# A change to a kernel

A Trainium2 kernel in raw Bass. Each change is traced through the code before it is run; then its result is given, and at the end why.

## The inputs

From the reference program:

~~~python
D_MODEL = 1024
BATCH = 1
SEQ = 256
DEPTH = 2
CHUNK = 64
N_MIXERS = 2
N_SSD_LAYERS = (DEPTH + 1) // 2
N_ATTN_LAYERS = DEPTH // 2
EPS = 1e-6
SSD_EXPAND = 2
SSD_D_INNER = SSD_EXPAND * D_MODEL
SSD_HEAD_DIM = 64
SSD_HEADS = SSD_D_INNER // SSD_HEAD_DIM
SSD_GROUPS = 4
SSD_HEADS_PER_GROUP = SSD_HEADS // SSD_GROUPS
SSD_STATE = 128
SSD_CONV = 4
SSD_CONV_CH = SSD_D_INNER + 2 * SSD_GROUPS * SSD_STATE
SSD_IN = SSD_D_INNER + SSD_CONV_CH + SSD_HEADS
ATTN_HEADS = 8
ATTN_HEAD_DIM = D_MODEL // ATTN_HEADS // 2
ATTN_V_DIM = 2 * ATTN_HEAD_DIM
ATTN_IN = 3 * D_MODEL
ROPE_THETA = 500000.0
ROPE_DIM = ATTN_HEAD_DIM // 4
Q_BLOCK = 128
D_FF = 2816
FFN_CONV = 3
HEAD_DIM = 64
MOBA_HEADS = D_MODEL // (2 * HEAD_DIM)
NSA_HEADS = D_MODEL // (2 * HEAD_DIM)
NSA_KV_GROUPS = 2
NSA_HPG = NSA_HEADS // NSA_KV_GROUPS
MOBA_BLOCK = 256
MOBA_TOPK = 3
CMP_LEN = 32
CMP_STRIDE = 16
SLC_BLOCK = 64
SLC_TOPN = 16
WINDOW = 512
Q_CHUNK = 128
RMS_EPS = 1e-6
NEG = -1e9
def setup_inputs(seed=0):
    out = dict(first_inputs(seed))
    for name, value in second_inputs(seed + 1).items():
        if name != "x":
            out[name + "_2"] = value
    return out
def setup_inputs(seed=0):
    import zlib
    import numpy as np
    out = dict(_drawn_inputs(seed))
    spreads = {}
    factors = {'ssd_conv_b': 3.223,
     'attn_q_norm_g': 3.396,
     'attn_k_norm_g': 3.476,
     'attn_lk1': 3.623,
     'attn_lq2': 2.825,
     'attn_lk2': 5.681,
     'attn_subln_g': 3.458,
     'ffn_conv_b': 4.284,
     'b_ada_2': 3.351,
     'pe_k_2': 25.615,
     'pe_v_2': 3.009}
    for name, (base, spread) in spreads.items():
        noise = np.random.default_rng([zlib.crc32(name.encode()), seed]).standard_normal(out[name].shape)
        drawn = base * np.exp(spread * noise) if base else spread * noise
        out[name] = __import__('jax').numpy.asarray(drawn.astype(out[name].dtype))
    for name, factor in factors.items():
        out[name] = (out[name] * factor).astype(out[name].dtype)
    return out
~~~

## The kernel

This version passes the check below. Parts that the changes do not touch are left out, as marked.

~~~python
from contextlib import ExitStack
import math
import numpy as np
import concourse.bass as bass
from concourse import mybir
F32 = mybir.dt.float32
F32R = mybir.dt.float32r
I32 = mybir.dt.int32
ALU = mybir.AluOpType
ACT = mybir.ActivationFunctionType
AX = mybir.AxisListType
P = 128
S = 256
# ... lines 14 to 17 left out
DEPTH = 2
# ... lines 19 to 58 left out
for _name, _n in (("ident", P), ("ones", P), ("block_ones", P), ("rope_perm", P), ("inv_freq", 1),
                  ("chunk_mask", S), ("causal_far", P), ("cmp_bias", TT * H_HEADS * CMP_T), ("cmp_ok", TT * CMP_T)):
    _const(_name, _n)
NCONSTS = CONSTS["_n"]
def constants():
# ... lines 64 to 69 left out
    put("ones", np.ones((P, P)))
# ... lines 71 to 119 left out
def core_steps():
    steps = {at: [(what, 2 * n), (what, 2 * n + 1)] for at, what, n in CORE_FILL}
    for at, (g, behind) in GROUP_SUM_AT.items():
        steps[at].insert(behind, ("sum", g))
    return steps
CORE_STEPS = core_steps()
OUT_FROM = min(at for at, what, _ in CORE_FILL if what == "out")
SILU_AT = {5: 1, 14: 2, 23: 3}
OUT_IN_CORE = sum(what == "out" for _, what, _ in CORE_FILL)
# ... lines 129 to 148 left out
QZ_ORDER = [0, 1, 2, 3, 16, 17, 18, 19] + [i for _, what, i in H_FILL if what == "qz"]
# ... lines 150 to 153 left out
def weight_chunks():
    plan = [("w_dt", 0, 1, KD * P)]
    plan += [("w_ssd_in", m // 2, 2, KD * P) for m in IN_ORDER[0::2]]
    for _, what, n in CORE_FILL:
# ... lines 158 to 180 left out
UNITS = [(c, part) for c, (_, _, n, _) in enumerate(CHUNKS) for part in range(n)]
def raw_counts():
    counts, slots = [], [0] * RAW_SLOTS
    for c, (name, _, units, _) in enumerate(CHUNKS):
# ... lines 185 to 188 left out
LAST_UNIT = {c: u for u, (c, _) in enumerate(UNITS)}
UNIT_OF = {(CHUNKS[c][0], 2 * CHUNKS[c][1] + part): u for u, (c, part) in enumerate(UNITS)}
N_MIX0, N_FFN0, N_MIX1, N_FFN1, N_HYB0, N_HYB1 = range(6)
# ... lines 192 to 194 left out
OPERAND_SETS = [(N_MIX0, True), (N_FFN0, False), (N_FFN0, True), (N_MIX1, False), (N_FFN1, False), (N_FFN1, True),
# ... lines 196 to 198 left out
LAST_HYBRID = DEPTH - 1
# ... lines 200 to 215 left out
    for layer in range(DEPTH):
# ... lines 217 to 239 left out
def ring_order():
    yield "banks", range(8)
    yield ("sum", N_MIX0), ("rstd", 2 * N_MIX0 + 1)
# ... lines 243 to 255 left out
    for h in range(SSD_HEADS):
# ... lines 257 to 263 left out
        for what, n in CORE_STEPS.get(h, ()):
# ... lines 265 to 268 left out
            if what == "sum":
# ... lines 270 to 274 left out
    def ffn(layer, n):
        for m in range(2 * FF_TILES):
            yield (("up", layer, m), lay_count("ups", layer, m + 1) if m < FIRST_UP else lay_count("ftap", layer, 2 * (m + 1)),
                   m + 1 if 3 <= m < FIRST_UP else None)
            if m == 2:
                yield ("sum", n), ("rstd", 2 * n + 1)
# ... lines 281 to 285 left out
    for i in range(len(ATTN_ITEMS) + 1):
        if i == 3:
            yield ("sum", N_MIX1), ("rstd", 2 * N_MIX1 + 1)
# ... lines 289 to 304 left out
    for layer in range(DEPTH):
        yield "banks", range(8) if layer == 0 else (3, 6, 7, 2, 4, 5, 0, 1)
        for n, (what, m) in enumerate(FIRST_H):
            if n == 3:
                yield ("sum", N_HYB0 + layer), ("rstd", 2 * (N_HYB0 + layer) + 1)
# ... lines 310 to 326 left out
        for _, what, i in H_FILL:
# ... lines 328 to 351 left out
def build_program(nc, d):
    ctx = ExitStack()
    with ctx:
# ... lines 355 to 362 left out
        consts_sb = sb("consts_sb", [P, NCONSTS])
        xT = sb("xT", [P, KD * S])
# ... lines 365 to 374 left out
        ones = sb("ones", [P, P])
# ... lines 376 to 380 left out
        bank = [ctx.enter_context(nc.psum_tensor(f"bank{i}", [P, 512], F32)) for i in range(8)]
        RING = ring_plan()
        def lay(name, layer, n):
            name, count = lay_count(name, layer, n)
            return sem(name), count
# ... lines 386 to 388 left out
        def con(name, at=0, n=None, rows=P):
            o, size = CONSTS[name]
            n = size if n is None else n
            return consts_sb[0:rows, o + at:o + at + n]
        def tile(buf, k, a=0, b=S):
            return buf[:, k * S + a:k * S + b]
        def operand(k, a=0, b=S):
            return h_hi[:, k * HS + a:k * HS + b]
        class Region:
# ... lines 398 to 404 left out
            def slots(self, count, n):
                return [self.get(n) for _ in range(count)]
# ... lines 407 to 476 left out
        def before_last(count, name):
            return UNIT_OF[name, count - 1] + LEAD - 1
        def sum_count(n, who):
            return sum(len(added(t, who)) for t in NORM_ADDS[0:n + 1])
# ... lines 481 to 506 left out
        def tensor_program():
            pe = nc.tensor
            def mm(out, lhsT, rhs, start, stop):
                return pe.matmul(out, lhsT, rhs, start=start, stop=stop, skip_group_check=True)
            def ring(key):
                at, before = RING[key]
                if before is not None:
                    pe.wait_ge(sem(before[0]), before[1])
                return bank[at]
            def accumulators(name):
                for signal, count in RING[name]:
                    pe.wait_ge(sem(signal), count)
            def project(us, outs, made=None, freed=None, width=S):
                for k in range(KD):
                    for u, out in zip(us, outs):
                        wh, wl = hi_of(u)[:, k * P:(k + 1) * P], lo_of(u)[:, k * P:(k + 1) * P]
                        if k == 0:
                            pe.wait_ge(sem("whi"), u + 1)
                        if made is not None:
                            pe.wait_ge(sem("hhi"), operands(*made, k))
                        mm(out[:, 0:width], wh, operand(k, 0, width), k == 0, False)
                        if made is not None:
                            pe.wait_ge(sem("hlo"), operands(*made, k))
                        mm(out[:, 0:S], wh, tile(h_lo, k), False, False)
                        if k == 0:
                            pe.wait_ge(sem("wlo"), u + 1)
                        last = mm(out[:, 0:width], wl, operand(k, 0, width), False, k == KD - 1)
                        if k == KD - 1:
                            last.then_inc(sem("unit"), 1)
                        elif freed:
                            last.then_inc(sem(freed), 1)
            def project_rows(u, outs, width, one_bank=False):
                for part in range(2):
                    pe.wait_ge(sem("whi"), u + part + 1)
                    pe.wait_ge(sem("wlo"), u + part + 1)
                    for tt in range(TT):
                        for k in range(KD // 2):
                            kk = part * KD // 2 + k
                            wh, wl = (w(u + part)[:, k * width:(k + 1) * width] for w in (hi_of, lo_of))
                            ah, al = operand(kk, tt * P, (tt + 1) * P), tile(h_lo, kk, tt * P, (tt + 1) * P)
                            mm(outs[tt], ah, wh, kk == 0 and not (one_bank and tt), False)
                            mm(outs[tt], ah, wl, False, False)
                            last = mm(outs[tt], al, wh, False, kk == KD - 1)
                    last.then_inc(sem("unit"), 1)
            def out_product(m, u, slot, first, last, acc):
                out = bank[acc[m // 2]][:, (m % 2) * S:(m % 2 + 1) * S]
                wh, wl = hi_of(u)[:, m * P:(m + 1) * P], lo_of(u)[:, m * P:(m + 1) * P]
                mm(out, wh, tile(g_hi, slot), first and m % 2 == 0, False)
                mm(out, wh, tile(g_lo, slot), False, False)
                return mm(out, wl, tile(g_hi, slot), False, last)
            def out_wait(u, g):
                pe.wait_ge(sem("whi"), u + 1)
                pe.wait_ge(sem("wlo"), u + 1)
                pe.wait_ge(sem("ghi"), g + 1)
                pe.wait_ge(sem("glo"), g + 1)
            def out_step(u, g, slot, first, acc=(4, 5, 6, 7)):
                out_wait(u, g)
                for m in range(KD):
                    t = out_product(m, u, slot, first, False, acc)
                t.then_inc(sem("unit"), 1)
            def out_finish(us, gs, slots, acc=(4, 5, 6, 7)):
                for u, g in zip(us, gs):
                    out_wait(u, g)
                for m in range(KD):
                    for u, slot in zip(us, slots):
                        t = out_product(m, u, slot, False, u == us[-1], acc)
                    if m == KD - 1:
                        t.then_inc(sem("unit"), len(us))
                    elif m % 2:
                        t.then_inc(sem("outbank"), 1)
            def norm_sum(n):
                takers = NORM_ADDS[n]
                bk = ring(("sum", n))
                b = bk[:, 0:S]
                left = [("sumP", sum_count(n, "G"), takers.find("G")), ("sumV", sum_count(n, "V"), takers.find("V"))]
                left += [("sq", KD * n + m + 1, m) for m, w in enumerate(takers) if w == "-"]
                left = [x for x in left if x[2] >= 0]
                buf = sq
                if n == N_MIX0:
                    pe.wait_ge(sem("ones"), 1)
                for i, (name, count, m) in enumerate(left):
                    pe.wait_ge(sem(name), count)
                    t = mm(b, ones[:, :], tile(buf, m), i == 0, i == len(left) - 1)
                    if n == N_MIX1:
# ... lines 591 to 598 stand in the diff
                    project([UNIT_OF["w_ssd_in", m]], [ring(("in", m))[:, 0:S]])
                    if m == 3:
                        b = ring("turn")
                        pe.wait_ge(sem("consts"), 16)
                        pe.wait_ge(sem("dt"), 16)
                        for i in range(5):
                            t = pe.transpose(b[:, i * hT:(i + 1) * hT], stack[:, i * P:(i + 1) * P],
                                             con("ident", 0, hT, hT))
                        t.then_inc(sem("turn"), 1)
                    if m == SCAN_FROM:
                        open_group(0)
                        for h in range(AHEAD):
                            decays(h)
            def open_group(g):
                b = ring(("cb", g))
                bg, cg = tile(b_sb, g), tile(c_sb, g)
                pe.wait_ge(sem("silu"), BC_TILES + GT * (g + 1))
                mm(b[:, 0:S], bg[:, 0:P], cg, True, True)
                mm(b[:, S:S + P], bg[:, P:S], cg[:, P:S], False, True).then_inc(sem("cbm"), 1)
                for tt in range(TT):
                    b = ring(("xt", g, tt))
                    for j in range(GT):
                        t = pe.transpose(b[:, j * P:(j + 1) * P], tile(xs_sb, g * GT + j, tt * P, (tt + 1) * P), ident)
                    t.then_inc(sem("xtm"), 1)
            def decays(h):
                b = ring(("dec", h))
                oneh = sel[:, h:h + 1].to_broadcast([2 * hT, P])
                if h == 0:
                    pe.wait_ge(sem("consts_r"), 2)
                    pe.wait_ge(sem("dta"), 4)
                    pe.wait_ge(sem("dt"), 17)
                mm(b[:, 0:S], oneh, acs_parts[:, :], True, True).then_inc(sem("dec"), 1)
            def pair_y(k):
                g, i = divmod(2 * k, GROUP_HEADS)
                b = ring(("y", k))
                xt = xt_slot[g % 2]
                if i == 0:
                    pe.wait_ge(sem("xt"), TT * (g + 1))
                pe.wait_ge(sem("mt"), 2 * (2 * k + 2))
                for part, cols, keys in ((0, slice(0, S), slice(0, S)), (1, slice(P, S), slice(S, S + P))):
                    for half in range(2):
                        mt = head_slot[(2 * k + half) % HEAD_SLOTS]
                        c0 = part * GT * P + (i + half) * SSD_P
                        t = mm(b[half * SSD_P:(half + 1) * SSD_P, cols], xt[:, c0:c0 + SSD_P], mt[:, keys], part == 0, part == 1)
                        if part:
                            t.then_inc(sem("yh"), 1)
            def group_sum(g):
                b = ring(("gsum", g))[:, 0:S]
                pe.wait_ge(sem("gadd"), (GT - 1) * (g + 1))
                mm(b, ones[:, :], tile(xs_sb, g * GT), True, True).then_inc(sem("gsum"), 1)
            def ssd_scan():
                for h in range(SSD_HEADS):
                    g, i = divmod(h, GROUP_HEADS)
                    if i == GROUP_HEADS - AHEAD - 1 and g + 1 < SSD_GROUPS:
                        open_group(g + 1)
                    if h + AHEAD < SSD_HEADS:
                        decays(h + AHEAD)
                    for what, k in CORE_STEPS.get(h, ()):
                        if what == "z":
                            m = CONV_TILES + k
                            project([UNIT_OF["w_ssd_in", m]], [ring(("in", m))[:, 0:S]])
                        elif what == "out":
                            if k == 0:
                                accumulators("ssd")
                            out_step(UNIT_OF["w_ssd_out", k], k, k % GU_SLOTS, k == 0)
                        else:
                            group_sum(k)
                    if h % 2:
                        pair_y(h // 2)
                for n in OUT_REST[:-1]:
                    for k in (2 * n, 2 * n + 1):
                        out_step(UNIT_OF["w_ssd_out", k], k, k % GU_SLOTS, k == 0)
                    if n == OUT_REST[0]:
                        group_sum(SSD_GROUPS - 1)
                ks = (XS_TILES - 2, XS_TILES - 1)
                out_finish([UNIT_OF["w_ssd_out", k] for k in ks], ks, [k % GU_SLOTS for k in ks])
            def ffn(layer, n):
                g0 = OPERAND0[f"ffn{layer}"]
                def up(m):
                    return UNIT_OF[f"w_up{layer}", m]
# ... lines 679 to 691 left out
            def attn_items(first, last):
                u0, v0 = UNIT_OF["w_attn_in", 0], UNIT_OF["w_attn_v", 0]
                for i in range(first, last):
                    if i < len(ATTN_ITEMS):
                        what, m = ATTN_ITEMS[i]
                        if i == 0:
                            ms = [m for _, m in ATTN_ITEMS[0:3]]
# ... lines 699 to 705 left out
                    for n in heads:
                        b = ring(("heads", n))[:, 0:S]
                        pe.wait_ge(sem("qsq"), n + 1)
                        mm(b, con("block_ones"), qk_sq[n % 6], True, True).then_inc(sem("headm"), 1)
                    for n in turns:
                        b = ring(("rot", n))[:, 0:S]
                        pe.wait_ge(sem("qn"), n + 1)
                        mm(b, con("rope_perm"), tile(q_sb if QK[n] < KD else k_sb, QK[n] % KD), True,
                           True).then_inc(sem("rotm"), 1)
            def attn_core():
                def scores(h):
# ... lines 717 to 719 left out
                    for qb in range(TT):
                        for c in range(2):
                            rows = slice(c * HD, (c + 1) * HD)
                            t = mm(bank[c][:, qb * P:qb * P + (qb + 1) * P], q_sb[rows, h * S + qb * P:h * S + (qb + 1) * P],
# ... lines 724 to 732 left out
                def values(h):
# ... lines 734 to 737 left out
                    mm(bank[3][:, 0:S], v_sb[:, h * P:(h + 1) * P], a_p[h % 2][:, 0:S], True, False)
                    mm(bank[3][:, P:S], v_sb[:, D + h * P:D + (h + 1) * P], a_p[h % 2][:, S:S + P], False,
                       True).then_inc(sem("aval"), 1)
                def mean_square(h):
                    pe.wait_ge(sem("aosq"), h + 1)
                    mm(bank[3][:, S:2 * S], ones[:, :], o_sq[h % 2], True, True).then_inc(sem("aosum"), 1)
# ... lines 744 to 784 left out
            def hybrid_projections(layer):
# ... lines 786 to 796 left out
                for i in range(2):
# ... lines 798 to 800 left out
                    for j in range(CMP_PAIRS):
                        rhs = slab3(i)[:, :, 2 * j:2 * j + (CMP_T - 1) * CMP_STRIDE + 1:CMP_STRIDE]
                        at = (i * CMP_PAIRS + j) * HD
                        t = mm(b[0:HD, 0:3 * CMP_T].rearrange("p (g t) -> p g t", g=3), ck[:, at:at + HD], rhs,
# ... lines 805 to 810 left out
                for c in range(2):
                    b = ring(("co", layer, c))
                    pe.wait_ge(*lay("gelu", layer, c + 1))
                    for g in range(2):
                        gx = gel[0:HD, c * 64 + g * 32:c * 64 + g * 32 + CMP_T]
                        if c == 0:
                            for half in range(2):
                                t = mm(b[half * HD:(half + 1) * HD, g * 32:g * 32 + CMP_T], ck2[0:HD, 0:HD], gx, g == 0, True)
                        else:
                            t = mm(b[0:CMP_T, g * HD:(g + 1) * HD], gx, ck2[0:HD, HD:2 * HD], g == 0, True)
                    t.then_inc(sem("com"), 1)
                q_tiles((17,))
                for qb in range(TT):
# ... lines 824 to 827 left out
                    for m in range(H_HEADS // 2):
                        t = mm(b[:, m * 2 * CMP_W:(m + 1) * 2 * CMP_W], qn_sb[:, m * S + qb * P:m * S + (qb + 1) * P],
# ... lines 830 to 832 left out
            def hybrid_core(layer):
                def scores(n):
# ... lines 835 to 839 left out
                    if qb is None:
                        pe.wait_ge(*lay("qz", layer, max(QZ_COUNT[4 + pair], QZ_COUNT[8 + pair])))
                        for q in range(TT):
                            for j in range(2):
                                rows = slice(j * HD, (j + 1) * HD)
                                t = mm(bank[j][:, q * P:q * P + (q + 1) * P], qm_sb[rows, pair * S + q * P:pair * S + (q + 1) * P],
                                       km_sb[rows, pair * S:pair * S + (q + 1) * P], q == 0, True)
                    else:
                        nk = (qb + 1) * P
                        for j in range(2):
                            rows = slice(j * HD, (j + 1) * HD)
                            t = mm(bank[j][:, 0:2 * nk].rearrange("p (k n) -> p k n", k=2),
# ... lines 852 to 862 left out
                def turn(n):
                    pe.wait_ge(*lay("bwg", layer, 5 * (n + 1)))
                    if n == 0:
                        pe.wait_ge(*lay("qz", layer, 8))
                        pe.wait_ge(*lay("cpT", layer, 1))
                    else:
                        pe.wait_ge(*lay("bp", layer, 2 * n))
                    for j in range(2):
                        for slot, head, part, nk, _ in softmax_rows(n):
                            if head != j:
                                continue
                            for kt in range(nk // P):
                                at = turned(n, part, kt)
                                t = pe.transpose(bank[2 + j][:, at:at + P], b_e[n % 2][:, slot * S + kt * P:slot * S + (kt + 1) * P],
                                                 ident)
                        t.then_inc(sem("btr"), 1)
                def values(n):
                    pair, qb = H_UNITS[n]
                    o = unit_out(n)
                    pe.wait_ge(*lay("bp", layer, 2 * (n + 1)))
                    if qb is None:
                        if pair < 2:
                            pe.wait_ge(*lay("yfull", layer, pair + 3))
                        pe.wait_ge(*lay("vm", layer, pair // 2 + 1))
                        for q, j, kt in ((0, 0, 0), (0, 1, 0), (1, 0, 0), (1, 0, 1), (1, 1, 0), (1, 1, 1)):
                            at = j * 2 * S + turned(n, q, kt)
                            h = 2 * pair + j
                            t = mm(o[j * HD:(j + 1) * HD, q * P:(q + 1) * P], vm[:, kt * 512 + h * HD:kt * 512 + (h + 1) * HD],
                                   b_p[n % 2][:, at:at + P], kt == 0, kt == q)
                    else:
                        if qb == 0:
                            if pair >= 2:
                                pe.wait_ge(*lay("yfull", layer, pair - 1))
                            both = pcT.rearrange("p (q w) -> p q w", q=TT)[:, :, (pair // 2) * P:(pair // 2 + 1) * P]
                            mm(o.rearrange("p (q w) -> p q w", q=TT), vc_pair[:, pair * P:(pair + 1) * P], both, True, False)
                        for kt in range(qb + 1):
                            for kind in range(2):
                                for j in range(2):
                                    at = j * 2 * S + turned(n, kind, kt)
                                    v0 = kt * VSG + kind * P + (pair // 2) * HD
                                    t = mm(o[j * HD:(j + 1) * HD, qb * P:(qb + 1) * P], vsw[:, v0:v0 + HD],
                                           b_p[n % 2][:, at:at + P], False, kt == qb and kind == 1)
                    t.then_inc(sem("bval"), 1)
                def fill(what, i):
                    if what == "vm":
                        b = ring((what, layer, i))
                        project_rows(UNIT_OF[f"w_vm{layer}", 2 * i], [b[:, tt * S:(tt + 1) * S] for tt in range(TT)], S, True)
                    else:
                        project([UNIT_OF[f"w_qz{layer}", i]], [ring((what, layer, i))[:, 0:S]])
                def out(i):
                    g = y_operand(layer, i)
                    if i == 0:
                        pe.wait_ge(*lay("bmax", layer, 4 * HC_UNITS))
                        pe.wait_ge(*lay("qz", layer, 20))
                    out_step(UNIT_OF[f"w_outk{layer}", i], g, g % GU_SLOTS, i == 0, H_ACC)
                for n in range(HC_UNITS):
                    scores(n)
                    fills = [(what, i) for at, what, i in H_FILL if at == n]
                    if n == 1:
                        compressed_turn()
                    fill(*fills[0])
                    if n >= 1:
                        turn(n - 1)
                    if n >= 2:
                        values(n - 2)
                    for what, i in fills[1:]:
                        fill(what, i)
                out(0)
                turn(HC_UNITS - 1)
                values(HC_UNITS - 2)
                out(1)
                values(HC_UNITS - 1)
                for i in range(2, KD - 2):
                    out(i)
            def hybrid_out(layer):
                last = (KD - 2, KD - 1)
                gs = [y_operand(layer, i) for i in last]
                out_finish([UNIT_OF[f"w_outk{layer}", i] for i in last], gs, [g % GU_SLOTS for g in gs], H_ACC)
                b = bank[2][:, 0:S]
                pe.wait_ge(*lay("yadd", layer, KD - 2))
# ... lines 943 to 948 stand in the diff
            attn_core()
            ffn(1, N_FFN1)
            for layer in range(DEPTH):
                hybrid_projections(layer)
                hybrid_core(layer)
                hybrid_out(layer)
        def scalar_program():
            act = nc.scalar
            at_table = [None]
            at_unit = [0]
            def table(name):
                if at_table[0] != name:
                    act.preload_act_table_set(name)
                    at_table[0] = name
            def ahead(u):
                while at_unit[0] <= min(u, len(UNITS) - 1):
                    v = at_unit[0]
                    c, part = UNITS[v]
                    if part == 0:
                        act.wait_ge(sem(f"raw{c % RAW_SLOTS}"), RAW_COUNT[c])
                    if v >= SPLIT_SLOTS:
                        act.wait_ge(sem("unit"), v - SPLIT_SLOTS + 1)
                    act.activation(hi_of(v), raw_of(v), ACT.Copy).then_inc(sem("whi"), 1)
                    at_unit[0] += 1
            def norm_root(n):
                table(LOG_EXP)
                w = S + TT if n == N_MIX1 else S
                act.wait_ge(sem("ssum"), n + 1)
                act.activation(rstd_sb[:, 0:w], bank[RING["sum", n][0]][:, 0:w], ACT.Ln, bias=eps_col,
                               scale=1.0 / D).then_inc(sem("rstd"), 1)
                act.wait_ge(sem("rstd"), 2 * n + 1)
                act.activation(rstd_sb[:, 0:w], rstd_sb[:, 0:w], ACT.Exp, scale=-0.5).then_inc(sem("rstd"), 1)
            def norm(n):
                norm_root(n)
                for k in range(KD):
                    act.wait_ge(sem("norm"), KD * n + k + 1)
                    act.activation(operand(k), tile(sq, k), ACT.Copy).then_inc(sem("hhi"), 1)
            def shift(layer):
                act.wait_ge(*lay("adaf", layer, 3))
                at = layer * 3 * KD
                act.activation(h_hi.rearrange("p (k s) -> p k s", s=HS)[:, :, S:S + 1], mod_sb[:, at:at + KD].unsqueeze(2),
                               ACT.Copy).then_inc(sem("shift"), 1)
            def square(n, m):
                act.activation(operand(m), tile(xT, m), ACT.Identity, bias=0.0, scale=gain(n, m)).then_inc(sem("hhi"), 1)
                act.activation(tile(sq, m), tile(xT, m), ACT.Square).then_inc(sem("sq"), 1)
            def residual_square(n, m):
                act.wait_ge(sem("res"), KD * (n - 1) + m + 1)
                square(n, m)
            def normed_operands(n, made, freed, layer, unit):
                for k in range(KD):
                    act.wait_ge(*lay(made, layer, k + 1))
                    if k < KD - 1:
                        act.wait_ge(*lay(freed, layer, k + 1))
                    else:
                        act.wait_ge(sem("unit"), unit + 1)
                    if n < N_HYB0:
                        act.activation(operand(k), tile(sq, k), ACT.Identity, bias=0.0, scale=gain(n, k)).then_inc(sem("hhi"), 1)
                    else:
                        at = layer * 3 * KD + k
                        act.activation(operand(k), tile(sq, k), ACT.Identity, bias=mod_sb[:, at:at + 1]).then_inc(sem("hhi"), 1)
            def gu_split(g, full, ready, count):
                act.wait_ge(sem(ready), count)
                if g >= GU_SLOTS:
                    act.wait_ge(sem("unit"), OPERAND_UNIT[g - GU_SLOTS] + 1)
                act.activation(tile(g_hi, g % GU_SLOTS), full, ACT.Copy).then_inc(sem("ghi"), 1)
            def out_split(k):
                gu_split(k, tile(z_sb, k), "nrm", k + 1)
            def ssd_projections():
                table(LOG_EXP)
                for k in range(KD):
                    if k % (KD // 2) == 0:
                        act.wait_ge(sem(f"x{2 * k // KD}"), 16)
                    act.activation(tile(sq, k), tile(xT, k), ACT.Square).then_inc(sem("sq"), 1)
                ahead(0)
                act.wait_ge(sem("eps"), 1)
                norm(N_MIX0)
                act.wait_ge(sem("consts"), 16)
                for part in range(2):
                    act.activation(sel[part * hT:(part + 1) * hT, :], con("ident", 0, hT, hT), ACT.Copy).then_inc(sem("consts_r"), 1)
                ahead(LEAD)
# ... lines 1029 to 1038 left out
                for m in IN_ORDER:
# ... lines 1040 to 1044 left out
                    if m < CONV_TILES:
# ... lines 1046 to 1048 left out
                        act.activation(in_acc[m % 4], bank[RING["in", m][0]][:, 0:S], ACT.Identity,
# ... lines 1050 to 1067 left out
            def z_tile(k):
# ... lines 1069 to 1072 left out
                act.activation(tile(z_sb, k), bank[RING["in", m][0]][:, 0:S], ACT.Copy).then_inc(sem("z"), 1)
            def open_group(g):
                for tt in range(TT):
# ... lines 1076 to 1078 left out
                    act.activation(xt_slot[g % 2][:, tt * GT * P:(tt + 1) * GT * P], bank[RING["xt", g, tt][0]][:, :],
                                   ACT.Copy).then_inc(sem("xt"), 1)
            def decays(h):
# ... lines 1082 to 1084 left out
                act.activation(dec[:, P:S], bank[RING["dec", h][0]][:, P:S], ACT.Exp,
# ... lines 1086 to 1095 left out
            def group_norm(g):
# ... lines 1097 to 1100 left out
                act.activation(ms_sb, bank[RING["gsum", g][0]][:, 0:S], ACT.Ln, bias=eps_col,
# ... lines 1102 to 1141 left out
            def ffn(layer, n):
# ... lines 1143 to 1149 left out
                for m in range(2 * FF_TILES + 2):
                    i, is_up = divmod(m, 2)
                    if m < 2 * FF_TILES:
# ... lines 1153 to 1166 left out
                        src = f_up[m] if m < FIRST_UP else bank[RING["up", layer, m][0]][:, 0:S]
# ... lines 1168 to 1188 left out
            def attn_items(first, last):
                for i in range(first, last):
                    if i < len(ATTN_ITEMS):
# ... lines 1192 to 1200 left out
                        else:
# ... lines 1202 to 1204 left out
                            for tt in range(TT):
                                act.activation(v_sb[:, tt * D + m * S:tt * D + (m + 1) * S], bank[RING["v", m, tt][0]][:, 0:S],
                                               ACT.Identity, bias=0.0, scale=rstd_sb[:, S + tt:S + tt + 1]).then_inc(sem("v"), 1)
                            ahead(u + LEAD + 1)
                    for n in trailing(i)[0]:
# ... lines 1210 to 1213 left out
                        act.activation(rs, bank[RING["heads", n][0]][:, 0:S], ACT.Ln, bias=eps_col,
# ... lines 1215 to 1297 left out
            def hybrid_projections(layer):
# ... lines 1299 to 1323 left out
                for tt in range(TT):
                    b = bank[RING["vsg", layer, tt][0]]
# ... lines 1326 to 1329 left out
                for i in range(2):
                    b = bank[RING["cmp", layer, i][0]]
# ... lines 1332 to 1339 left out
            def q_evict(layer, m):
                kind, k = ("qn", "qm", "km", "zm", "zn")[m // 4], m % 4
                b = bank[RING["qz", layer, m][0]][:, 0:S]
# ... lines 1343 to 1348 left out
            def hybrid_core(layer):
                table(LOG_EXP)
                g0 = y_operand(layer, 0)
                def weights(n):
                    for slot, j, part, nk, _ in softmax_rows(n):
# ... lines 1354 to 1365 left out
                def evict(what, i):
                    if what == "qz":
                        q_evict(layer, i)
                    else:
                        act.wait_ge(sem("unit"), UNIT_OF[f"w_vm{layer}", 2 * i + 1] + 1)
                        act.activation(vm.rearrange("p (t c s) -> p c t s", t=TT, c=2)[:, i],
                                       bank[RING["vm", layer, i][0]][:, :].rearrange("p (t s) -> p t s", t=TT),
# ... lines 1373 to 1408 left out
            def hybrid_out(layer):
# ... lines 1410 to 1422 left out
                if layer < LAST_HYBRID:
# ... lines 1424 to 1437 left out
        def vector_program():
# ... lines 1439 to 1446 left out
            def norm(n):
                def normed(k):
                    dve.scalar_tensor_tensor(tile(sq, k), tile(xT, k), par("mix_g", k), rstd_sb[:, 0:S], ALU.mult,
# ... lines 1450 to 1464 left out
            def residual(n, m, b):
                dve.tensor_tensor(tile(xT, m), b, tile(xT, m), ALU.add).then_inc(sem("res"), 1)
            def low_part(n, m, full=False):
# ... lines 1468 to 1473 left out
                dve.scalar_tensor_tensor(tile(h_lo, m), tile(sq if full else xT, m), gain(n, m), operand(m).bitcast(F32),
# ... lines 1475 to 1495 left out
            def dt_chain():
                count = [0]
                def link(ins):
                    ins.then_inc(sem("dt"), 1)
                    count[0] += 1
                    dve.wait_ge(sem("dt"), count[0])
                dve.wait_ge(sem("unit"), UNIT_OF["w_dt", 0] + 1)
                link(dve.tensor_scalar(dts, bank[RING["dt"][0]][0:hT, 0:S], par("dt_bias", rows=hT), None, ALU.add))
# ... lines 1504 to 1521 left out
            def ssd_projections():
                dve.memset(eps_col, EPS).then_inc(sem("eps"), 1)
                dve.memset(ones[:, :], 1.0).then_inc(sem("ones"), 1)
                for m in range(KD):
                    square_add(N_MIX0, m)
                dve.wait_ge(sem("params"), 16)
                ahead(0)
                norm(N_MIX0)
# ... lines 1530 to 1532 left out
                for at, m in enumerate(IN_ORDER):
# ... lines 1534 to 1540 left out
                    if m < CONV_TILES:
                        b, acc = bank[RING["in", m][0]], in_acc[m % 4]
# ... lines 1543 to 1550 left out
                    if m == 3:
                        dve.wait_ge(sem("turn"), 1)
                        dve.tensor_copy(tok, bank[RING["turn"][0]][:, 0:5 * hT]).then_inc(sem("dt"), 1)
# ... lines 1554 to 1562 left out
            def open_group(g):
# ... lines 1564 to 1566 left out
                b = bank[RING["cb", g][0]][:, 0:3 * P]
# ... lines 1568 to 1570 left out
            def differences(h):
                b, dec = bank[RING["dec", h][0]], head_slot[h % HEAD_SLOTS]
# ... lines 1573 to 1588 left out
            def pair_y(k):
                dve.wait_ge(sem("yh"), 2 * k + 2)
                dve.scalar_tensor_tensor(tile(xs_sb, k), tile(xs_sb, k), par("ssd_d", k),
                                         bank[RING["y", k][0]][:, 0:S], ALU.mult, ALU.add).then_inc(sem("y"), 1)
# ... lines 1593 to 1650 left out
            def ffn(layer, n):
                base = layer * (FFN_TAPS + 1) * 2 * FF_TILES
                g0 = OPERAND0[f"ffn{layer}"]
                def up_evict(m):
                    dve.wait_ge(sem("unit"), UNIT_OF[f"w_up{layer}", m] + 1)
                    dve.tensor_tensor(f_up[m], bank[RING["up", layer, m][0]][:, 0:S], rstd_sb[:, 0:S],
                                      ALU.mult).then_inc(sem("ups"), 1)
                for m in range(2 * FF_TILES + 2):
# ... lines 1659 to 1661 left out
                    if m < 2 * FF_TILES:
# ... lines 1663 to 1675 left out
                        b, acc = f_up[m] if m < FIRST_UP else bank[RING["up", layer, m][0]][:, 0:S], f_acc[m % 6]
# ... lines 1677 to 1705 left out
            def positions():
                count = [0]
                def link(ins):
                    ins.then_inc(sem("trig"), 1)
                    count[0] += 1
# ... lines 1711 to 1722 left out
                for part in TWO_PI_PARTS:
                    dve.wait_ge(sem("trig"), count[0])
# ... lines 1725 to 1754 left out
            def item_evict(i):
                if i < len(ATTN_ITEMS):
                    what, m = ATTN_ITEMS[i]
                    if what == "qk":
                        dve.wait_ge(sem("unit"), item_unit(i) + 1)
                        dve.tensor_tensor(tile(q_sb if m < KD else k_sb, m % KD), bank[RING["qk", m][0]][:, 0:S],
# ... lines 1761 to 1763 left out
            def item_rest(i):
# ... lines 1765 to 1770 left out
                for n in turns:
# ... lines 1772 to 1775 left out
                    dve.tensor_tensor(s2, bank[RING["rot", n][0]][:, 0:S], sin_sb, ALU.mult).then_inc(sem("rot"), 1)
# ... lines 1777 to 1869 left out
            def hybrid_projections(layer):
                n = N_HYB0 + layer
                biases = [0]
                def evict(i):
                    what, m = FIRST_H[i]
                    b = bank[RING[what, layer, m][0]]
# ... lines 1876 to 1898 left out
                for k in range(KD):
                    dve.scalar_tensor_tensor(tile(sq, k), tile(xT, k), gain(n, k), rstd_sb[:, 0:S], ALU.mult,
# ... lines 1901 to 1918 left out
                for i in range(2):
                    dve.wait_ge(*lay("cmpm", layer, i + 1))
                    dve.tensor_copy(st[0:HD, i:i + 1], bank[RING["cmp", layer, i][0]][0:HD, 2 * CMP_T:2 * CMP_T + 1]
                                    ).then_inc(sem("stc"), 1)
                ahead(UNIT_OF[f"w_qz{layer}", 16] + LEAD)
                for c in range(2):
                    b = bank[RING["co", layer, c][0]]
# ... lines 1926 to 1945 left out
            def compressed_scores(layer, qb):
# ... lines 1947 to 1951 left out
                dve.tensor_tensor(v3, heads_of(bank[RING["cs", layer, qb][0]][:, 0:W8])[:, :, 0:CMP_T],
# ... lines 1953 to 1959 left out
            def compressed_weights(layer, qb):
                count = [4 * qb]
                def link(ins):
                    ins.then_inc(sem("cw"), 1)
                    count[0] += 1
                    dve.wait_ge(*lay("cw", layer, count[0]))
# ... lines 1966 to 1974 left out
            def hybrid_core(layer):
# ... lines 1976 to 1988 left out
                def scaled(n):
# ... lines 1990 to 1994 left out
                    for slot, j, part, nk, _ in softmax_rows(n):
# ... lines 1996 to 2012 left out
                for n in range(HC_UNITS):
# ... lines 2014 to 2018 left out
                    if n == 1:
                        dve.wait_ge(*lay("ctm", layer, 1))
                        dve.tensor_copy(pcT, bank[RING["ct", layer][0]][:, :]).then_inc(sem("cpT"), 1)
# ... lines 2022 to 2036 left out
            def hybrid_out(layer):
# ... lines 2038 to 2046 left out
                if layer < LAST_HYBRID:
                    shift(layer + 1)
                dve.wait_ge(*lay("yrs", layer, 2))
                for k in range(KD):
                    dve.scalar_tensor_tensor(tile(zs, k), y_acc(k), mod[:, 2 * KD + k:2 * KD + k + 1], rstd_sb[:, 0:S],
                                             ALU.mult, ALU.mult).then_inc(sem("yn"), 1)
                    if k % 2 == 0:
                        dve.wait_ge(*lay("yn", layer, k + 1))
                        dve.tensor_tensor(tile(xT, k), tile(xT, k), tile(zs, k), ALU.add).then_inc(sem("xa"), 1)
                    if layer < LAST_HYBRID and k >= 2:
                        low_part(N_HYB0 + layer + 1, k - 2)
                if layer < LAST_HYBRID:
# ... lines 2059 to 2070 left out
        def gpsimd_program():
# ... lines 2072 to 2089 left out
            def normed(n):
                pool.wait_ge(sem("rstd"), 2 * n + 2)
                for k in range(KD):
                    pool.tensor_tensor(tile(sq, k), tile(xT, k), rstd_sb[:, 0:S], ALU.mult).then_inc(sem("xn"), 1)
            def y_residual(layer):
                for k in range(1, KD, 2):
                    pool.wait_ge(*lay("yn", layer, k + 1))
                    pool.tensor_tensor(tile(xT, k), tile(xT, k), tile(zs, k), ALU.add).then_inc(sem("xg"), 1)
# ... lines 2098 to 2103 left out
            square_adds(N_MIX0)
# ... lines 2105 to 2119 left out
        def sync_program():
# ... lines 2121 to 2137 left out
            def other(what):
                if what[0] == "ada":
                    _, layer, j = what
# ... lines 2141 to 2159 left out
            for i in range(2):
                sp.dma_start(xT[:, i * half:(i + 1) * half], d["x"][:, i * half:(i + 1) * half]).then_inc(sem(f"x{i}"), 16)
            weights(0)
            sp.dma_start(params_sb[:, :], d["params"]).then_inc(sem("params"), 16)
            sp.dma_start(consts_sb[:, :], d["consts"]).then_inc(sem("consts"), 16)
# ... lines 2165 to 2172 left out
            for i in range(parts):
                at = slice(i * KD * S // parts, (i + 1) * KD * S // parts)
                sp.wait_ge(*lay("xa", LAST_HYBRID, i + 1))
                sp.wait_ge(*lay("xg", LAST_HYBRID, i + 1))
                sp.dma_start(d["out"][:, at], xT[:, at]).then_inc(sem("out"), 16)
# ... lines 2178 to 2273 left out
~~~

## The check

Each version is built for the chip and then run in the instruction-level simulator with its race detector on. The run must end, and the outputs must be finite and agree with the reference within bounds. A version can fail by a data race, a semaphore race, a deadlock, NaN or inf, wrong values, a read of memory that it has not written, or a refusal by the build. The simulator fills memory that was never written with NaN and refuses most reads of bytes that still belong to an earlier tile.

## Change 1, to the kernel above

~~~diff
--- before.py
+++ after.py
@@ -591,8 +591,12 @@
                         for tt in range(TT):
                             t = mm(bk[:, S + tt:S + tt + 1], tile(buf, m, tt * P, (tt + 1) * P), ones[:, 0:1], False, i == len(left) - 1)
                 t.then_inc(sem("ssum"), 1)
+            def spare(b, rhs, count):
+                for _ in range(count):
+                    mm(b[:, 0:S], ones[:, :], rhs, True, True)
             def ssd_projections():
                 norm_sum(N_MIX0)
+                spare(bank[7], tile(xT, 0), 5)
                 project([UNIT_OF["w_dt", 0]], [ring("dt")[:, 0:S]], (N_MIX0, True))
                 project([UNIT_OF["w_ssd_in", m] for m in IN_ORDER[0:3]], [ring(("in", m))[:, 0:S] for m in IN_ORDER[0:3]])
                 for m in IN_ORDER[3:]:
@@ -943,6 +947,8 @@
                 mm(b, ones[:, :], tile(ys, 0), True, False)
                 pe.wait_ge(*lay("ysq", layer, KD))
                 mm(b, ones[:, :], tile(ys, KD - 1), False, True).then_inc(sem("ysum"), 1)
+                if layer < LAST_HYBRID:
+                    spare(bank[3], consts_sb[:, 0:S], 6)
             ssd_projections()
             ssd_scan()
             ffn(0, N_FFN0)
~~~

### Trace

1. The hunks, in order.
   - Hunk 1a adds `spare(b, rhs, count)`: `count` matmuls with `ones` stationary and `rhs` moving, into `b[:, 0:S]`, each with start and stop True and no increment.
   - Hunk 1b calls `spare(bank[7], tile(xT, 0), 5)` between `norm_sum(N_MIX0)` and the `dt` projection. It touches bank 7 columns 0:256, xT columns 0:256 and `ones`.
   - Hunk 2 calls `spare(bank[3], consts_sb[:, 0:S], 6)` after the `ysum` matmul when `layer < LAST_HYBRID`. `LAST_HYBRID = DEPTH - 1 = 1`, so it runs only for layer 0. It touches bank 3 columns 0:256 and the first 256 constants.

2. Operand legality. `ones` is [128,128], and each rhs is [128,256]. Contraction is 128, and the output is 128 partitions by 256 fp32, or 1024 bytes inside a 2 KiB bank. `ones`, `xT` and `consts_sb` are all made by `sb(name, shape)` with no dtype argument, so they share one default type. That type accepts `memset(ones[:, :], 1.0)`, and `con(...)` slices already serve as matmul operands. The group check is skipped in `mm`. All operands are in SBUF and the output is in PSUM, so this closes.

3. Is `ones` written before the first spare? DVE does `memset(ones[:, :], 1.0).then_inc(sem("ones"), 1)`, and `norm_sum` executes `pe.wait_ge(sem("ones"), 1)` for `n == N_MIX0`. The spare follows on the same queue. Closed.

4. Is xT tile 0 there? SP loads `xT[:, 0:half]` with `x0` += 16, and PE has no direct wait on `x0`. ACT waits `x0 >= 16` at k = 0, then squares tile 0 and increments `sq`. `norm_sum` waits for `sumP`, `sumV` or `sq` counts to complete a sum over eight squares. The first takes its data from squares, so any of these waits lies behind ACT's wait on `x0`. The bodies of the square adds are left out, but their input is `sq`, written by ACT. The chain DMA, ACT, adder, PE orders the read.

5. Could a writer of xT overtake the spare read? `norm(N_MIX0)` writes `tile(sq, k)` and only reads xT. The first printed writer is `residual`, which adds a PSUM output to xT. Its output comes from `out_finish`, which issues long after the spare. The Trainium skill (TensorE) states that matmuls start and complete in program order, so a later matmul's `outbank` or `unit` increment covers the earlier spare.

6. Is bank 7 in use at that moment? `ring_order` opens with `"banks", range(8)` and then `("sum", N_MIX0)`. Read as rotation, sum takes 0, dt takes 1, and the first three `in` tiles take 2, 3, 4. Bank 7 falls to a later tile. `ring_plan` itself is left out, but only the sum bank can have a reader here. ACT's `norm_root` reads `RING["sum", n]`, the first entry. Nothing before it has given bank 7 a reader.

7. Do leftover values or bits in bank 7 matter? Its next PE user is `project`, whose first matmul has `k == 0` as start, so the 256 columns are overwritten. The dec and gsum users come later, with start True. Both writers are on full row tiles of one engine, in order. Readers wait on increments of later matmuls. No collision arises.

8. Bank 3 in hunk 2. In layer 0's core, `turn(n)` transposes into `bank[2 + j]`, so unit `HC_UNITS - 1` is the last printed user. Could its reader still be running? `values(HC_UNITS - 1)` waits `bp` for `2 * HC_UNITS`, the same kind of count that `turn(n)` uses, `2 * n`, before overwriting these banks. That wait precedes `out(2)` onward and `hybrid_out`. The last turned weights have therefore been taken out.

9. Could bank 3 be in `H_ACC`, still to be read through `y_acc`? The definition is left out. `turn(HC_UNITS - 1)` writes banks 2 and 3 after `out(0)` has opened the accumulation with start flags. A shared bank would lose partial sums, so 2 and 3 are outside it. `unit_out` banks are likewise open while turns write. Layer 1's list starts with 3, then 6, 7, 2, which agrees with bank 3 being free earliest and 2 held by `ysum`.

10. After the spare, layer 1's first projection takes bank 3 and starts afresh; any wait in its `ring` is met later in PE order. The spare does not touch bank 2, so ACT's read of the `ysum` bank runs against a different bank.

11. The constants read. `consts_sb[:, 0:256]` is covered by the single DMA of `d["consts"]`, sized [P, NCONSTS], and PE waits `consts >= 16` at `m == 3`. No printed line writes `consts_sb` again. The spare results are never read, so their magnitude is immaterial.

12. Counts. Spare adds no increment, so `unit`, `ssum` and `ysum` totals are unchanged; `ssum` and `ysum` still attach to their own matmuls, issued before the spares. No wait is added, so no new cycle exists. The extra matmuls only keep PE busy.

13. The riskiest access is the write to bank 3 in hybrid layer 0, closed by `pe.wait_ge(*lay("bp", layer, 2 * (n + 1)))` at the last unit. The forecast is a pass, with a small remainder for the omitted bank plan.

Verdict before the run: it passes the check (chance of passing: 94 in 100).

### Result

The version passed the check. It also gave the right result on a Trainium2 chip.

## Why change 1 passed

A near version failed with a data race:

~~~text
PsumBankConflict: PSUM bank conflict (core 0): Activation READ(bank0) and the earlier PE WRITE(bank0) both use PSUM bank 0, partitions 0-31, and nothing orders them: the earlier instruction is PE instruction #10 and engine Activation is only synchronized with PE instructions through #5.
Prior Instruction I-470 :  PE Matmult out=[dt.float32@bank0_set+256:[[512, 128], [1, 256]]] in=[dt.float32@xT_set:[[2048, 128], [1, 256]], dt.float32@ones_set:[[128, 128], [1, 128]]] start_tensor_calc=False stop_tensor_calc=True tile_size=(128, 128) tile_position=(0, 0) 
[cut]
~~~

From that version to this one:

~~~diff
--- before.py
+++ after.py
@@ -594,8 +594,8 @@
             def spare(b, rhs, count):
                 for _ in range(count):
-                    mm(b[:, S:2 * S], ones[:, :], rhs, False, True)
+                    mm(b[:, 0:S], ones[:, :], rhs, True, True)
             def ssd_projections():
                 norm_sum(N_MIX0)
-                spare(bank[RING["sum", N_MIX0][0]], tile(xT, 0), 5)
+                spare(bank[7], tile(xT, 0), 5)
                 project([UNIT_OF["w_dt", 0]], [ring("dt")[:, 0:S]], (N_MIX0, True))
                 project([UNIT_OF["w_ssd_in", m] for m in IN_ORDER[0:3]], [ring(("in", m))[:, 0:S] for m in IN_ORDER[0:3]])
@@ -949,5 +949,5 @@
                 mm(b, ones[:, :], tile(ys, KD - 1), False, True).then_inc(sem("ysum"), 1)
                 if layer < LAST_HYBRID:
-                    spare(bank[2], consts_sb[:, 0:S], 6)
+                    spare(bank[3], consts_sb[:, 0:S], 6)
             ssd_projections()
             ssd_scan()
~~~

The riskiest place is just after `t.then_inc(sem("ssum"), 1)`. ACT waits `act.wait_ge(sem("ssum"), n + 1)` and then reads `bank[RING["sum", n][0]][:, 0:w]`, while PE runs on into the five spare matmuls.

The near version aimed these at `bank[RING["sum", N_MIX0][0]]`, columns `S:2 * S`. Its message shows that write, `bank0_set+256`, as a matmul of `xT_set` with `ones_set`. Activation READ(bank0) was synchronized with PE only through #5, and the spare was #10. The semaphore covers the sum's last matmul, not the ones behind it. Disjoint columns do not help: the Trainium skill (PSUM) says two engines on one bank and quadrant collide at any address.

Here `spare(bank[7], tile(xT, 0), 5)` keeps the writes off the bank ACT reads. The printed ring opens with `"banks", range(8)` and the sum, which the message confirms as bank 0. No printed earlier user has bank 7. Its next user is not printed; if it is a `project` output, its first matmul has start True at `k == 0`.

The second call moves from `bank[2]`, which holds the `ysum` result, to `bank[3]`. The same conflict there is likely but not run. Bank 3's last turned weights are waited for by `pe.wait_ge(*lay("bp", layer, 2 * (n + 1)))` in the last `values`.

The trace in hindsight. The forecast was right. Step 6 decided the first call: ACT reads the sum bank, and bank 7 is another one. Step 10 did the same for banks 2 and 3. The near version's message confirms the sum in bank 0 and shows that a write there after `ssum` is unordered with ACT. 

Steps 6 to 10 rest partly on left-out lines: `ring_plan` and part of `ring_order` (which also decide bank 7's next user in step 7), the body that raises `bp`, `H_ACC`, `unit_out` and the reader after `ysum`. Step 2 rests on the left-out `sb` helper, and step 4 on the left-out square adds. The pass settles those doubts for the simulator, and the chip run gave the right result.

To carry over. When filler matmuls are added behind a matmul whose increment releases a reader, check that they write a different PSUM bank from the one being read, since that increment does not cover them and disjoint columns do not help. Check also that the chosen bank's last reader has been waited for and that its next accumulation begins with start True.
